# A change to a kernel

A Trainium2 kernel in raw Bass. Each change is traced through the code before it is run; then its result is given, and at the end why.

## The inputs

From the reference program:

~~~python
D_MODEL = 1024
BATCH = 1
SEQ = 256
DEPTH = 2
DEC_BATCH = 1
DEC_SEQ = 256
PAST_LEN = 128
D_FF = 2816
CONF_WIDTH = D_MODEL
CONF_KERNEL = 31
SSD_EXPAND = 2
SSD_INNER = SSD_EXPAND * D_MODEL
SSD_HEAD_DIM = 64
SSD_HEADS = SSD_INNER // SSD_HEAD_DIM
SSD_GROUPS = 8
SSD_STATE = 128
SSD_CONV = 5
SSD_CHUNK = 128
SSD_CONV_DIM = SSD_INNER + 2 * SSD_GROUPS * SSD_STATE
N_IN = 2 * CONF_WIDTH + SSD_INNER + SSD_CONV_DIM + 2 * SSD_HEADS + 2 * D_MODEL
EPS = 1e-6
kernel_name = "hybrid_conformer_ssd_gated_encoder"
_drawn_inputs = setup_inputs
def setup_inputs(seed: int = 0) -> dict:
    key = jax.random.key(seed)
    ks = jax.random.split(key, 32)
    f32 = jnp.float32
    nrm = lambda k, shape, s: jax.random.normal(k, shape, f32) * s
    gain = lambda k, shape: 1.0 + 0.02 * jax.random.normal(k, shape, f32)
    u_dt = jax.random.uniform(ks[20], (DEPTH, 2, SSD_HEADS), f32)
    dt0 = jnp.exp(u_dt * (math.log(0.1) - math.log(0.001)) + math.log(0.001))
    dt_bias = dt0 + jnp.log(-jnp.expm1(-dt0))
    A_log = jnp.log(jax.random.uniform(ks[21], (DEPTH, 2, SSD_HEADS), f32, minval=1.0, maxval=16.0))
    return {
        "x_prompt": jax.random.normal(ks[0], (BATCH, SEQ, D_MODEL), f32),
        "x_sample": jax.random.normal(ks[1], (DEC_BATCH, DEC_SEQ, D_MODEL), f32),
        "ffn1_norm": gain(ks[2], (DEPTH, D_MODEL)),
        "ffn1_w_up": nrm(ks[3], (DEPTH, D_MODEL, 2 * D_FF), D_MODEL ** -0.5),
        "ffn1_w_down": nrm(ks[4], (DEPTH, D_FF, D_MODEL), D_FF ** -0.5),
        "mix_norm": gain(ks[5], (DEPTH, D_MODEL)),
        "w_in": nrm(ks[6], (DEPTH, D_MODEL, N_IN), D_MODEL ** -0.5),
        "gate_bias": nrm(ks[7], (DEPTH, 2 * D_MODEL), 0.02),
        "conf_dw_w": nrm(ks[8], (DEPTH, CONF_KERNEL, CONF_WIDTH), CONF_KERNEL ** -0.5),
        "conf_dw_b": nrm(ks[9], (DEPTH, CONF_WIDTH), 0.02),
        "conf_ln_g": gain(ks[10], (DEPTH, CONF_WIDTH)),
        "conf_ln_b": nrm(ks[11], (DEPTH, CONF_WIDTH), 0.02),
        "conf_w_out": nrm(ks[12], (DEPTH, CONF_WIDTH, D_MODEL), CONF_WIDTH ** -0.5),
        "ssd_conv_w": nrm(ks[13], (DEPTH, SSD_CONV, SSD_CONV_DIM), SSD_CONV ** -0.5),
        "ssd_conv_b": nrm(ks[14], (DEPTH, SSD_CONV_DIM), 0.02),
        "ssd_dt_bias": dt_bias,
        "ssd_A_log": A_log,
        "ssd_D": 1.0 + 0.1 * jax.random.normal(ks[15], (DEPTH, SSD_HEADS), f32),
        "ssd_norm": gain(ks[16], (DEPTH, SSD_INNER)),
        "ssd_w_out": nrm(ks[17], (DEPTH, SSD_INNER, D_MODEL), SSD_INNER ** -0.5),
        "w_o": nrm(ks[18], (DEPTH, D_MODEL, D_MODEL), D_MODEL ** -0.5),
        "ffn2_norm": gain(ks[19], (DEPTH, D_MODEL)),
        "ffn2_w_up": nrm(ks[22], (DEPTH, D_MODEL, 2 * D_FF), D_MODEL ** -0.5),
        "ffn2_w_down": nrm(ks[23], (DEPTH, D_FF, D_MODEL), D_FF ** -0.5),
        "final_norm": gain(ks[24], (D_MODEL,)),
    }
def setup_inputs(seed=0):
    import zlib
    import numpy as np
    out = dict(_drawn_inputs(seed))
    spreads = {}
    factors = {'ffn1_norm': 4.079,
     'gate_bias': 8.0,
     'conf_dw_b': 3.501,
     'conf_ln_g': 27.127,
     'conf_ln_b': 28.727,
     'ssd_conv_b': 2.752,
     'ssd_norm': 19.461,
     'ffn2_norm': 5.839,
     'final_norm': 8.164}
    for name, (base, spread) in spreads.items():
        noise = np.random.default_rng([zlib.crc32(name.encode()), seed]).standard_normal(out[name].shape)
        drawn = base * np.exp(spread * noise) if base else spread * noise
        out[name] = __import__('jax').numpy.asarray(drawn.astype(out[name].dtype))
    for name, factor in factors.items():
        out[name] = (out[name] * factor).astype(out[name].dtype)
    return out
~~~

## The kernel

This version passes the check below. Parts that the changes do not touch are left out, as marked.

~~~python
from contextlib import ExitStack
import concourse.bass as bass
from concourse import mybir
F32 = mybir.dt.float32
F32R = mybir.dt.float32r
ALU = mybir.AluOpType
ACT = mybir.ActivationFunctionType
P = 128
RING = 4
AHEAD = 3
EPS = 1e-6
BIG = 1e9
HEAD = 64
HPG = 4
TAPS = 5
def trunk(nc, io):
    x_prompt, x_sample = io["x_prompt"], io["x_sample"]
    SEQ, DM = x_prompt.shape[1:]
# ... lines 19 to 22 left out
    T = 2 * SEQ
    KD = DM // P
    FT = FF // P
    NG = KD
    XT_ = 2 * KD
    NH = NG * HPG
    GF = HPG * HEAD
    NC = T // P
# ... lines 31 to 39 left out
    PARTS = [(0, 8), (8, 8), (16, FT - 16)]
# ... lines 41 to 59 left out
    NCONST = 11 + 3 * DEPTH
    ND, NA = 20, 4
    NB = NC // 2
# ... lines 63 to 68 stand in the diff
    W_IN, W_CONF, W_SSD, W_O = (kview(io[n]) for n in ("w_in", "conf_w_out", "ssd_w_out", "w_o"))
    with ExitStack() as ctx:
        def sb(name, shape, dt=F32, at=ctx):
            return at.enter_context(nc.sbuf_tensor(name, shape, dt))
        def sem(name):
            return ctx.enter_context(nc.semaphore(name))
# ... lines 75 to 81 stand in the diff
        dtbA = sb("dtbA", [2 * NH, 2, DEPTH])
# ... lines 83 to 95 stand in the diff
        ulo = sb("ulo", [P, KD, T], F32R)
        whi = sb("whi", [P, RING, 8 * P], F32R)
        wlo = sb("wlo", [P, RING, 8 * P], F32R)
# ... lines 99 to 104 left out
        never = sb("never", [P, 2, P], F32R)
        with ExitStack() as s0:
            stage = sb("stage", [P, DEPTH * 5, P], at=s0)
            x_tm = sb("x_tm", [P, NC, DM], at=s0)
            dall = sb("dall", [P, DEPTH, NH], at=s0)
            neverf = sb("neverf", [P, 2, P], at=s0)
        with ExitStack() as s5:
            o_tm = sb("o_tm", [P, NC, DM], at=s5)
# ... lines 113 to 120 stand in the diff
            du = sb("du", [2 * NH, T], at=s2)
            dl = sb("dl", [2 * NH, T], at=s2)
            dc = sb("dc", [2 * NH, T], at=s2)
# ... lines 124 to 130 stand in the diff
            M = sb("M", [P, 2, 2, HPG, 2, P], at=s3)
        ga = sb("ga", [P, KD, T])
        with ExitStack() as s3:
            mixer_even = mixer_tiles(s3, 0)
        hhi = sb("hhi", [P, KD, T], F32R)
        hlo = sb("hlo", [P, KD, T], F32R)
        with ExitStack() as s1:
            fa = sb("fa", [P, 2, T], at=s1)
            fb = sb("fb", [P, 2, T], at=s1)
        with ExitStack() as s3:
# ... lines 141 to 148 stand in the diff
        mtmp = sb("mtmp", [P, 2, T])
        mu = sb("mu", [P, T])
        with ExitStack() as s4:
            yraw = sb("yraw", [P, 4, T], at=s4)
        cv = sb("cv", [P, KD, T])
        mixer = (mixer_even, mixer_odd)
        near, far = (uhi, ulo), (hhi, hlo)
        def first_of(L):
            return far if L % 2 else near
# ... lines 158 to 161 left out
        bank = [ctx.enter_context(nc.psum_tensor(f"bank{i}", [P, 512], F32)) for i in range(8)]
        pool_passed, pe_passed, dve_passed = (sem(n) for n in "pool_passed pe_passed dve_passed".split())
        raw_in = [sem(f"raw_in{i}") for i in range(RING)]
        yr_in = [sem(f"yr_in{i}") for i in range(4)]
        hi_ready, lo_ready, slab_done = (
            sem(n) for n in "hi_ready lo_ready slab_done".split())
        consts_in, const_made, const_fix, x_in, prm_ps, prm2_ready, negA_exp, negA_ready = (
            sem(n) for n in "consts_in const_made const_fix x_in prm_ps prm2_ready negA_exp negA_ready".split())
        prm_ready, x_ps, x_done = (
            sem(n) for n in "prm_ready x_ps x_done".split())
        sq_ready, sq_added, stat_mm, lnr, r_ready, nt_ready, nhi_ready, u_ready, a_read, nm_hi, nm_lo, raw_out, tgs_ready, gate_mul = (
# ... lines 173 to 182 stand in the diff
            sem(n) for n in "conv_tap mid_tap bc_ready z_ready zcopied xt_ps sc_ps xt_ready sc_ready".split())
        seg_ps, e_ready, m_added, m_ready, y_ps, gate_mid, gated, xd_ready = (
            sem(n) for n in "seg_ps e_ready m_added m_ready y_ps gate_mid gated xd_ready".split())
        gsq, gsq_sum, gst_ps, gln, gr_ready, y2_ready, y_out = (
            sem(n) for n in "gsq gsq_sum gst_ps gln gr_ready y2_ready y_out".split())
        cw_ready, unit_tap_done, unit_done, c_out = (
            sem(n) for n in "cw_ready unit_tap_done unit_done c_out".split())
        yhi_ready, y_split, gate_ready, mix_b = (
            sem(n) for n in "yhi_ready y_split gate_ready mix_b".split())
        cv_in, cv_sum, mu_ps, mu_ready, d_ready, lsq, lsum, lst_ps, lln, lr_ready, n_ready, ns_ready = (
            sem(n) for n in "cv_in cv_sum mu_ps mu_ready d_ready lsq lsum lst_ps lln lr_ready n_ready ns_ready".split())
        chi_ready, c_split, ya_mid, mix_ready, mhi_ready, m_split = (
            sem(n) for n in "chi_ready c_split ya_mid mix_ready mhi_ready m_split".split())
        gb_in, fin_ps, fin_ready, fin_stat, fin_ln, fin_r, out_lo, out_hi, out_done = (
            sem(n) for n in "gb_in fin_ps fin_ready fin_stat fin_ln fin_r out_lo out_hi out_done".split())
        block = ctx.enter_context(nc.Block())
        XL = 2 * KD * len(PARTS) + KD
        X_WO = KD * len(PARTS)
        TAP_SLICES = [(0, 8), (8, 14), (14, 18), (18, 23), (23, 25), (25, 25), (25, 29), (29, DWK)]
        C_EARLY = 5
        Y_SLICES = [(), (0, 1), (2, 3), (), (4, 5), (6, 7), (), ()]
# ... lines 204 to 209 stand in the diff
        def stage_rows(row, n, block):
            return stage[row:row + n, :, :].rearrange("r (l b) p -> r l b p", b=5)[:, :, block, :]
# ... lines 212 to 218 left out
        def _(sp):
# ... lines 220 to 224 left out
            for r in range(2):
                src = (x_prompt, x_sample)[r].rearrange("b (c p) d -> p (b c) d", p=P)
# ... lines 227 to 270 left out
            sp.wait_ge(out_done, 16 * NC)
        @block.gpsimd
        def _(pool):
            g_ = nc.gpsimd
            for free, n in ((lo_ready, RING), (slab_done, RING), (sq_added, 1), (ab_free, 2), (pad_ready, 2), (cv_ready, 2), (z_ready, 2),
                            (y_split, 4), (ya_mid, 2)):
                pool.sem_inc(free, n)
# ... lines 278 to 304 stand in the diff
                    pool.dma_start(y_dram[g * 2 - 4:g * 2 - 2].rearrange("k p t -> p k t"), yz[:, :, :]).then_inc(y_out, 16)
                if ssd:
                    pool.wait_ge(unit_done, U + 1)
                    pool.sem_inc(pool_passed, 1)
                    pool.dma_start(c_dram[:, g - 1:g].rearrange("r o p t -> p (r o) t"),
                                   vp[:, U % 2, :, HALO:HALO + SEQ]).then_inc(c_out, 16)
            for L in range(DEPTH):
# ... lines 312 to 317 stand in the diff
                g_.memset(xpad[:, :, :, :], 0.0).then_inc(pad_zero, 1)
# ... lines 319 to 334 stand in the diff
                pool.wait_ge(y_out, (L * NG + NG) * 16)
                for k in range(XT_):
                    if k == 4:
                        group(L, NG + 1, False, True)
                    if k == XT_ - 2:
                        pool.wait_ge(y_out, (L * NG + NG) * 16 + 16)
                    pool.wait_ge(y_split, L * XT_ + k + 1)
                    pool.sem_inc(pool_passed, 1)
                    pool.dma_start(yraw[:, k % 4, :], y_dram[k]).then_inc(yr_in[k % 4], 16)
                pool.wait_ge(c_out, (L * NG + NG) * 16 + 16)
# ... lines 345 to 353 left out
        def _(act):
            a_ = nc.scalar
            def split(s4, q):
                t = q + AHEAD
                act.wait_ge(raw_in[t % RING], s4 * 16 + 16 * (t // RING + 1))
                act.wait_ge(slab_done, s4 * 4 + (t + 1))
                a_.activation(whi[:, t % RING, :], wraw[:, t % RING, :], ACT.Copy).then_inc(hi_ready, 1)
# ... lines 361 to 375 left out
            for b, name in ((1, "conf_dw_w"), (3, "ssd_conv_w")):
                src = io[name].rearrange("l k (t p) -> (k t) l p", p=P)
                a_.dma_start(stage_rows(0, P, b), src[0:P]).then_inc(consts_in, 16)
                a_.dma_start(stage_rows(0, src.shape[0] - P, b + 1), src[P:]).then_inc(consts_in, 16)
            a_.dma_start(dall[:, :, :], io["ssd_D"].unsqueeze(0).broadcast_to([P, DEPTH, NH])).then_inc(consts_in, 16)
            for l in range(DEPTH):
# ... lines 382 to 388 stand in the diff
                act.wait_ge(prm_ps, 2 * l + 1)
# ... lines 390 to 396 stand in the diff
                rows = slice(half * HEAD, (half + 1) * HEAD)
                a_.activation(dskip[rows, :].rearrange("p (l t) -> p l t", l=DEPTH), dall[rows, :, half:NH:2], ACT.Copy).then_inc(prm2_ready, 1)
            a_.activation(negA[:, :], dtbA[:, 1, :], ACT.Exp).then_inc(negA_exp, 1)
            for t in range(AHEAD):
                act.wait_ge(raw_in[t], 16)
                a_.activation(whi[:, t, :], wraw[:, t, :], ACT.Copy).then_inc(hi_ready, 1)
            act.wait_ge(prm2_ready, 2 * DEPTH + 4)
            def high(N, k):
                a_.activation(operand_of(N)[0][:, k, :], xf[:, k, :], ACT.Copy, scale=gain(N, k)).then_inc(nhi_ready, 1)
# ... lines 406 to 426 left out
            def ffn(L, f, base):
                N = L * 3 + 2 * f
# ... lines 429 to 454 left out
            def dt_steps(L, t):
                if t == 0:
                    act.wait_ge(dt_dve, L * ND + 2)
                    a_.activation(de[:, :], dx[:, :], ACT.Abs).then_inc(dt_act, 1)
                    act.wait_ge(dt_act, L * NA + 1)
                    a_.activation(de[:, :], de[:, :], ACT.Exp, scale=-1.0).then_inc(dt_act, 1)
                if t == 2:
                    act.wait_ge(dt_dve, L * ND + 3)
                    a_.activation(dl[:, :], du[:, :], ACT.Ln).then_inc(dt_act, 1)
                if t == 3:
                    act.wait_ge(dt_dve, L * ND + 11)
                    a_.activation(dl[:, :], dl[:, :], ACT.Ln).then_inc(dt_act, 1)
                if t == 4:
                    act.wait_ge(dtr_ps, L + 1)
                    a_.activation(aT[:, :, :], bank[6][:, 0:2 * T // 4].rearrange("p (c x) -> p c x", c=NC), ACT.Copy).then_inc(dtr_ev, 1)
                if t == 5:
                    act.wait_ge(rt_ps, L + 1)
                    for b in range(2):
# ... lines 473 to 509 stand in the diff
                        need(act, y_ps, H * 2 - 2 + r + 1)
                    if e in (0, 2):
                        dst, src = M[:, r, e // 2, :, e // 2, :], bank[2 + 2 * e]
                    elif e in (1, 3):
                        dst, src = bank[1 + 2 * e][:, :].rearrange("p (h i) -> p h i", h=HPG), bank[1 + 2 * e]
                    else:
                        dst, src = M[:, r, e - 4, :, 5 - e, :], bank[2 + 4 * (e - 4)]
                    a_.activation(dst, src[:, :].rearrange("p (h i) -> p h i", h=HPG), ACT.Exp).then_inc(e_ready, 1)
                for t in range(8):
                    if t == 0:
                        if norm:
                            act.wait_ge(gated, n * NB + NB)
# ... lines 522 to 524 left out
                        if ssd:
                            conv_silu(H, 2)
                            conv_silu(H, 3)
                            act.wait_ge(z_ready, H * 2 + 4)
                            need(act, gated, H * NB)
                            for j in range(2):
# ... lines 531 to 538 stand in the diff
                    if slabs and not ssd and t < 2:
                        step(t)
                        if t == 0:
                            need(act, v_ready, G)
                        a_.activation((tg if t == 0 else znew[:, 0])[:, :], bank[t][:, :], ACT.Copy).then_inc(raw_out, 1)
                    if slabs and not ssd and t == 2:
                        act.wait_ge(tgs_ready, L + 1)
                        a_.activation(tg[:, :], tg[:, :], ACT.Tanh, scale=0.5).then_inc(tg_ready, 1)
# ... lines 547 to 566 left out
                    if ssd and t == 4:
                        act.wait_ge(y_out, H * 16 + 16)
                        for j in range(2):
                            a_.activation(yz[:, j, :], bc[:, 2 + j, :], ACT.Copy,
                                          scale=dskip[:, L * XT_ + g * 2 + (j - 2):L * XT_ + g * 2 + (j - 1)]).then_inc(xd_ready, 1)
                    if slabs and 2 <= t < 6:
# ... lines 573 to 582 left out
                        a_.activation(bc[:, j, :], bank[t % 2][:, :], ACT.Identity, scale=prm[:, mid:mid + 1],
                                      bias=prm[:, P_CB + col:P_CB + col + 1]).then_inc(mid_tap, 1)
                        a_.activation(xpad[:, t % 2, :, 2:2 + SEQ], bank[t % 2][:, :].rearrange("p (r t) -> p r t", r=2),
                                      ACT.Copy).then_inc(pad_ready, 1)
                    if ssd and t in (1, 3):
                        for e in range(4):
                            decay(t // 2, e)
# ... lines 590 to 597 stand in the diff
                            act.wait_ge(v_ready, G + 1)
                        if t == 6 and ssd:
                            act.wait_ge(zcopied, G * 2)
                        a_.activation(znew[:, t - 6, :], bank[t % 2][:, :], ACT.Silu).then_inc(z_ready, 1)
                    if slabs and t >= 6:
# ... lines 603 to 605 left out
            def y_hi(L, k):
                act.wait_ge(yr_in[k % 4], L * (XT_ // 4 * 16) + 16 * (k // 4 + 1))
                half = (second_of(L), first_of(L))[k // KD]
                a_.activation(half[0][:, k % KD, :], yraw[:, k % 4, :], ACT.Copy).then_inc(yhi_ready, 1)
            for L in range(DEPTH):
                ffn(L, 0, 0)
                norm_root(L * 3 + 1)
                dt_steps(L, 0)
                for k in range(KD):
                    act.wait_ge(nt_ready, L * KD + k + 1)
                    if k < KD - 1:
# ... lines 617 to 623 stand in the diff
                    if t == 0:
                        act.wait_ge(dt_act, L * NA + NA)
                    a_.activation(mix[:, t, :], bank[t % 2][:, :], ACT.Tanh, scale=0.5,
                                  bias=hbias[:, KD + t:KD + t + 1]).then_inc(gate_ready, 1)
                def gate_a(t):
                    a_.activation(ga[:, t, :], bank[t % 2][:, :], ACT.Tanh, scale=0.5,
# ... lines 630 to 681 left out
        def _(dve):
            v_ = nc.vector
            def split(s4, q):
                t = q + AHEAD
                dve.wait_ge(hi_ready, s4 * 4 + (t + 1))
                v_.tensor_tensor(wlo[:, t % RING, :], wraw[:, t % RING, :], f32(whi[:, t % RING, :]), ALU.subtract).then_inc(lo_ready, 1)
# ... lines 688 to 734 left out
            def low(N, k):
# ... lines 736 to 739 left out
            def ffn(L, f, base):
                N = L * 3 + 2 * f
# ... lines 742 to 747 left out
                if f == 0:
                    src = prm2[:, bass.ds(L, 1), :]
# ... lines 750 to 784 left out
            def dt_steps(L, t):
# ... lines 786 to 791 left out
                if t == 2:
# ... lines 793 to 804 left out
                    v_.tensor_tensor(dx[:, :], dx[:, :], dc[:, :], ALU.add).then_inc(dt_dve, 1)
                    dve.wait_ge(dt_dve, d0 + 9)
                    dve.wait_ge(dt_act, L * NA + 3)
                    v_.tensor_tensor(dtf[:, 0, :], dx[:, :], dl[:, :], ALU.add).then_inc(dt_dve, 1)
                    dve.wait_ge(dt_dve, d0 + 10)
                    v_.tensor_scalar(dl[:, :], dtf[:, 0, :], 1e-37, None, ALU.max).then_inc(dt_dve, 1)
                    v_.tensor_scalar(dtf[:, 1, :], dtf[:, 0, :], negA[:, L:L + 1], None, ALU.mult).then_inc(dt_dve, 1)
                if t == 5:
                    dve.wait_ge(dt_act, L * NA + 4)
                    dve.wait_ge(rt_ps, L + 1)
                    for b in range(2):
# ... lines 816 to 825 stand in the diff
                            last = 0 if d else P - 1
# ... lines 827 to 840 stand in the diff
                v_.tensor_tensor(lo[:, k % KD, :], yraw[:, k % 4, :], f32(hi[:, k % KD, :]), ALU.subtract).then_inc(y_split, 1)
            def group(L, g, slabs, ssd, norm, gate=False):
                G = L * NG + g
# ... lines 844 to 850 stand in the diff
                    if k == 0:
                        need(dve, unit_tap_done, U * DWK)
                        w = prm[:, P_DW:P_CW].rearrange("p (k t) -> p k t", t=KD)[:, :, tile:tile + 1]
                        v_.tensor_scalar(cwg[:, :].unsqueeze(2), w, 0.5, None, ALU.mult).then_inc(cw_ready, 1)
                        dve.wait_ge(cw_ready, U + 1)
                        dve.wait_ge(v_ready, U + 1)
                        dve.wait_ge(pad_zero, L * 2 + 2)
# ... lines 858 to 866 left out
                def conv_tap_of(j, k):
                    col = [g + 2 * KD, g + 3 * KD, g * 2, g * 2 + 1][j]
                    dst = bc[:, j, :].rearrange("p (r t) -> p r t", r=2)
                    src = xpad[:, j % 2, :, k:k + SEQ]
# ... lines 871 to 899 left out
                for t in range(8):
# ... lines 901 to 929 left out
                                                    op0=ALU.mult, op1=ALU.mult).then_inc(y2_ready, 1)
                    if ssd and t in (3, 5):
# ... lines 932 to 944 stand in the diff
                    if g == NG + 1:
                        for k in Y_SLICES[t]:
                            y_lo(L, k)
                    if t == 7 and ssd:
                        dve.wait_ge(unit_tap_done, U * DWK + DWK)
                        v_.tensor_tensor(vp[:, U % 2, :, HALO:HALO + SEQ], cacc[:, 0, :].rearrange("p (r t) -> p r t", r=2),
                                         cacc[:, 1, :].rearrange("p (r t) -> p r t", r=2), ALU.add).then_inc(unit_done, 1)
            def conf_low(L, k):
                dve.wait_ge(chi_ready, L * KD + k + 1)
# ... lines 954 to 960 stand in the diff
                dt_steps(L, 0)
                for k in range(KD):
                    v_.scalar_tensor_tensor(out=tn[:, k, :], in0=xf[:, k, :], scalar=gain(L * 3 + 1, k),
                                            in1=rbc[:, :], op0=ALU.mult, op1=ALU.mult).then_inc(nt_ready, 1)
                for k in range(KD):
                    dve.wait_ge(nm_hi, L * KD + k + 1)
                    v_.tensor_tensor(lo[:, k, :], tn[:, k, :], f32(hi[:, k, :]), ALU.subtract).then_inc(nm_lo, 1)
# ... lines 968 to 1031 left out
        def _(pe):
            t_ = nc.tensor
            def three(out, slot, k0, nk, hi, lo, start, stop, at=0):
                for k in range(nk):
                    w = slice((k0 + k) * P, (k0 + k + 1) * P)
                    for a, b in ((whi, hi), (whi, lo), (wlo, hi)):
                        ins = t_.matmul(out, a[:, slot, w], b[:, at + k, :], start=start and k == 0 and a is whi and b is hi,
                                        stop=stop and k == nk - 1 and a is wlo)
                return ins
# ... lines 1041 to 1047 stand in the diff
                    pe.wait_ge(x_done, m - 1)
                for c in range(NC):
                    ins = t_.transpose(bank[m % 2][:, chunk(c)], x_tm[:, c, m * P:(m + 1) * P], ident[:, :])
# ... lines 1051 to 1081 left out
            def ffn(L, f, base):
                N = L * 3 + 2 * f
# ... lines 1084 to 1117 left out
            def dt_steps(L, t):
                if t == 4:
                    pe.wait_ge(dt_dve, L * ND + 12)
                    pe.sem_inc(pe_passed, 1)
                    for c in range(NC):
                        ins = t_.transpose(bank[6][:, c * 2 * NH:(c + 1) * 2 * NH], dtf[:, 1, chunk(c)], ident[0:2 * NH, 0:2 * NH])
                    ins.then_inc(dtr_ps, 1)
                if t == 5:
                    pe.wait_ge(dtr_ev, L + 1)
                    for c in range(NC):
                        ins = t_.matmul(bank[2 + c // 2][0:2 * NH, (c % 2) * 2 * P:(c % 2 + 1) * 2 * P], aT[:, c, :],
                                        ul[:, :, :].rearrange("p d i -> p (d i)"), start=True, stop=True)
                    ins.then_inc(rt_ps, 1)
            def group(L, g, slabs, ssd, norm, gate=None):
# ... lines 1132 to 1155 stand in the diff
                        for c in range(2):
                            for half in range(2):
                                h = 2 * j + half
                                ins = t_.matmul(bank[4 + r][half * HEAD:(half + 1) * HEAD, j * SEQ:(j + 1) * SEQ],
                                                xT[:, 2 * r + c, h * HEAD:(h + 1) * HEAD],
# ... lines 1161 to 1171 left out
                for t in range(8):
# ... lines 1173 to 1204 left out
                    if t == 1 and norm:
                        pe.wait_ge(gsq_sum, n + 1)
                        if ssd:
                            pe.wait_ge(sc_ready, H * 2 + 1)
# ... lines 1209 to 1217 stand in the diff
                    if t == 3 and ssd:
                        seg_diag(1)
                    if t == 4 and ssd:
# ... lines 1221 to 1223 left out
                        pe.wait_ge(sc_ready, H * 2 + 2)
# ... lines 1225 to 1280 left out
def kernel(**inputs):
# ... lines 1282 to 1287 left out
    for name in _INS:
        a = _np.ascontiguousarray(inputs[name])
        arrays[f"in_{name}"] = a
        io[name] = nc.dram_tensor(f"in_{name}", a.shape, _mybir.dt.from_np(a.dtype), kind="ExternalInput").ap()
    for i, name in enumerate(("x_prompt", "x_sample")):
        a = arrays[f"in_{name}"]
        io[f"out_{i}"] = nc.dram_tensor(f"out_{i}", a.shape, _mybir.dt.from_np(a.dtype), kind="ExternalOutput").ap()
# ... lines 1295 to 1297 left out
~~~

## The check

Each version is built for the chip and then run in the instruction-level simulator with its race detector on. The run must end, and the outputs must be finite and agree with the reference within bounds. A version can fail by a data race, a semaphore race, a deadlock, NaN or inf, wrong values, a read of memory that it has not written, or a refusal by the build. The simulator fills memory that was never written with NaN and refuses most reads of bytes that still belong to an earlier tile.

## Change 1, to the kernel above

~~~diff
--- before.py
+++ after.py
@@ -63,6 +63,13 @@
     EPR, EPG = 6, 12
     c_dram = nc.dram_tensor("conv_spill", [2, KD, P, SEQ], F32, kind="Internal").ap()
     y_dram = nc.dram_tensor("y_spill", [XT_, P, T], F32, kind="Internal").ap()
+    KINDS, RW = 4, 4 * HPG * P
+    r_dram = nc.dram_tensor("r_image", [2 * KINDS, NH, RW + P], F32, kind="Internal").ap()
+    l_dram = nc.dram_tensor("l_image", [2 * KINDS, NH, 8 * P], F32, kind="Internal").ap()
+    r_diag = r_dram[:, :, 0:RW].rearrange("k h (c w) -> k h c w", c=4)[:, :, :, 0:P]
+    r_rows = r_dram.rearrange("k (g h) w -> k g (h w)", h=HPG)[:, :, 0:HPG * RW].rearrange("k g (h c w) -> k g h c w", h=HPG, c=2)
+    l_rows = l_dram.rearrange("k (g h) (c w) -> k g h c w", h=HPG, c=2)
+    l_own = l_dram.rearrange("k h (c a w) -> k h c a w", c=2, a=2)
     kview = lambda w: w.rearrange("l (k p) f -> p (l k) f", p=P)
     W_UP = [kview(io["ffn1_w_up"]), kview(io["ffn2_w_up"])]
     W_DOWN = [kview(io["ffn1_w_down"]), kview(io["ffn2_w_down"])]
@@ -75,7 +82,6 @@
         ident = sb("ident", [P, P])
         ones = sb("ones", [P, P])
         identr = sb("identr", [P, P], F32R)
-        selm = sb("selm", [P, NH])
         prm2 = sb("prm2", [P, DEPTH, NPRM])
         prm = sb("prm", [P, NPRM])
         dskip = sb("dskip", [P, DEPTH * XT_])
@@ -83,13 +89,13 @@
         negA = sb("negA", [2 * NH, DEPTH])
         hbias = sb("hbias", [P, 2 * KD])
         eps_t = sb("eps_t", [P, 1])
-        line_up = sb("line_up", [P, 104])
+        line_up = sb("line_up", [P, 136])
         def mixer_tiles(at, n):
             tiles = [sb(f"{name}{n}", shape, at=at) for name, shape in (("tg", [P, T]), ("bc", [P, 4, T]), ("znew", [P, 2, T]))]
             with ExitStack() as early:
                 tn = sb(f"tn{n}", [P, KD, T], at=early)
-            return (*tiles, sb(f"xT{n}", [P, NC, GF], at=at), sb(f"R{n}", [P, 2, 2, HPG, P], F32R, at=at),
-                    sb(f"SC{n}", [P, NC, SEQ], at=at), sb(f"LX{n}", [P, NC, P], F32R, at=at), tn)
+            return (*tiles, sb(f"xT{n}", [P, NC, GF], at=at), sb(f"RB{n}", [P, 2, 2, HPG * P], F32R, at=at),
+                    sb(f"SC{n}", [P, NC, SEQ], at=at), tn)
         with ExitStack() as s6:
             mixer_odd = mixer_tiles(s6, 1)
         uhi = sb("uhi", [P, KD, T], F32R)
@@ -113,8 +119,15 @@
             gb = sb("gb", [P, DM], at=s5)
             r_tm = sb("r_tm", [P, NC], at=s5)
         with ExitStack() as s2:
-            wd_raw = sb("wd_raw", [P, 8, P], at=s2)
-            wd_hi = sb("wd_hi", [P, 8, P], F32R, at=s2)
+            with ExitStack() as s2a:
+                wd_raw = sb("wd_raw", [P, 8, P], at=s2a)
+            qhi = sb("qhi", [2 * NH, 2, 2, P], F32R, at=s2)
+            qlo = sb("qlo", [2 * NH, 2, 2, P], F32R, at=s2)
+            with ExitStack() as s2b:
+                wd_hi = sb("wd_hi", [P, 8, P], F32R, at=s2b)
+            dlo = sb("dlo", [2 * NH, 2, 2, P], F32R, at=s2)
+            dxlo = sb("dxlo", [2 * NH, NB, P], F32R, at=s2)
+            wd_pad = sb("wd_pad", [P, NB, P], at=s2)
             wd_lo = sb("wd_lo", [P, 8, P], F32R, at=s2)
             dx = sb("dx", [2 * NH, T], at=s2)
             de = sb("de", [2 * NH, T], at=s2)
@@ -124,7 +137,7 @@
             dtf = sb("dtf", [2 * NH, 2, T], at=s2)
             aT = sb("aT", [P, NC, 2 * NH], at=s2)
             dcx = sb("dcx", [2 * NH, NB, P], at=s2)
-            dhi = sb("dhi", [2 * NH, NC, P], F32R, at=s2)
+            dhi = sb("dhi", [2 * NH, 2, 2, P], F32R, at=s2)
             dxhi = sb("dxhi", [2 * NH, NB, P], F32R, at=s2)
         mix = sb("mix", [P, KD, T])
         with ExitStack() as s3:
@@ -141,8 +154,8 @@
             yz = sb("yz", [P, 2, T], at=s3)
             xpad = sb("xpad", [P, 2, 2, SEQ + TAPS - 1], at=s3)
             zcur = sb("zcur", [P, 2, T], at=s3)
-            Q = sb("Q", [P, 2, NC, P], F32R, at=s3)
-            Lr = sb("Lr", [P, 2, NC, P], F32R, at=s3)
+            spare = sb("spare", [P, NC, 2, P], at=s3)
+            LB = sb("LB", [P, 2, 2, 2, P], F32R, at=s3)
             cacc = sb("cacc", [P, 2, T], at=s3)
             vp = sb("vp", [P, 2, 2, SEQ + 2 * HALO], at=s3)
             cwg = sb("cwg", [P, DWK], at=s3)
@@ -173,10 +186,11 @@
             sem(n) for n in "sq_ready sq_added stat_mm lnr r_ready nt_ready nhi_ready u_ready a_read nm_hi nm_lo raw_out tgs_ready gate_mul".split())
         ab_free, fa_ready, silu_ready, h_ready, hhi_ready, hlo_ready = (
             sem(n) for n in "ab_free fa_ready silu_ready h_ready hhi_ready hlo_ready".split())
-        wd_in, wd_hi_ready, wd_lo_ready, dt_ps, dt_dve, dt_act, dtr_ps, dtr_ev, rt_ps, q_hi, d_hi = (
-            sem(n) for n in "wd_in wd_hi_ready wd_lo_ready dt_ps dt_dve dt_act dtr_ps dtr_ev rt_ps q_hi d_hi".split())
-        q_ready, l_hi, l_ready, ones_set, rs_ready = (
-            sem(n) for n in "q_ready l_hi l_ready ones_set rs_ready".split())
+        wd_in, wd_hi_ready, wd_lo_ready, dt_ps, dt_dve, dt_act, dtr_ps, dtr_ev, rt_ps, q_hi, q_ready, d_hi, d_lo = (
+            sem(n) for n in "wd_in wd_hi_ready wd_lo_ready dt_ps dt_dve dt_act dtr_ps dtr_ev rt_ps q_hi q_ready d_hi d_lo".split())
+        image_zero, image_set, image_fill, hi_out, lo_out = (
+            sem(n) for n in "image_zero image_set image_fill hi_out lo_out".split())
+        seg_in = [sem(f"seg_in{i}") for i in range(2)]
         tg_ready, v_ready, v_out, pad_zero, pad_ready, cv_ready = (
             sem(n) for n in "tg_ready v_ready v_out pad_zero pad_ready cv_ready".split())
         conv_tap, mid_tap, bc_ready, z_ready, zcopied, xt_ps, sc_ps, xt_ready, sc_ready = (
@@ -204,6 +218,18 @@
         f32 = lambda ap: ap.bitcast(F32)
         chunk = lambda c: slice(c * P, (c + 1) * P)
         request = lambda r: slice(r * SEQ, (r + 1) * SEQ)
+        def seg_rows(c, d):
+            return slice((2 * c + d) * NH, (2 * c + d) * NH + KINDS * HPG)
+        def by_chunk(tile, d):
+            return f32(tile[d * NH:(d + 1) * NH, :, :, :]).rearrange("h c r i -> h c (r i)")
+        def by_pair(tile, d):
+            return f32(tile[d * NH:(d + 1) * NH, :, :, :]).rearrange("h c r i -> h (c r) i")
+        def l_to(kind, d):
+            return l_own[d * KINDS + kind, :, :, 0, :]
+        def x_to(kind, d):
+            return l_own[d * KINDS + kind, :, 1 - d, 1, :]
+        def x_from(tile, d):
+            return f32(tile[d * NH:(d + 1) * NH, :, :]).rearrange("h r i -> h (r i)")
         def need(engine, semaphore, n):
             if n > 0:
                 engine.wait_ge(semaphore, n)
@@ -278,27 +304,33 @@
             g_.memset(ident[:, :], 0.0).then_inc(const_made, 1)
             g_.memset(ones[:, :], 1.0).then_inc(const_made, 1)
             g_.memset(ul[:, :, :], 1.0).then_inc(const_made, 1)
-            g_.memset(selm[:, :], 0.0).then_inc(const_made, 1)
             g_.memset(eps_t[:, :], EPS).then_inc(const_made, 1)
-            pool.wait_ge(const_made, 5)
+            pool.wait_ge(const_made, 4)
             g_.affine_select(out=ident[:, :], in_=ident[:, :], compare_op=ALU.not_equal, fill=1.0, base=0,
                              pattern=[[-1, P]], channel_multiplier=1).then_inc(const_fix, 1)
             g_.affine_select(out=ul[:, 0, :], in_=ul[:, 0, :], compare_op=ALU.is_ge, fill=0.0, base=0,
                              pattern=[[1, P]], channel_multiplier=-1).then_inc(const_fix, 1)
             g_.affine_select(out=ul[:, 1, :], in_=ul[:, 1, :], compare_op=ALU.is_ge, fill=0.0, base=0,
                              pattern=[[-1, P]], channel_multiplier=1).then_inc(const_fix, 1)
-            for q in range(P // NH):
-                pool.wait_ge(const_fix, 3 + q)
-                pool.sem_inc(pool_passed, 1)
-                g_.affine_select(out=selm[:, :], in_=selm[:, :], compare_op=ALU.not_equal, fill=1.0, base=-q * NH,
-                                 pattern=[[-1, NH]], channel_multiplier=1).then_inc(const_fix, 1)
-            pool.wait_ge(const_fix, 7)
+            pool.wait_ge(const_fix, 3)
             g_.tensor_scalar(neverf[:, :, :], ul[:, :, :], -1.0, BIG, ALU.add, ALU.mult).then_inc(const_fix, 1)
             for row, name, free in ((0, "ffn1_norm", v_out), (KD, "mix_norm", y_out), (2 * KD, "ffn2_norm", c_out)):
                 g_.dma_start(stage_rows(row, KD, 0), io[name].rearrange("l (t p) -> t l p", p=P)).then_inc(free, 16)
+            def seg_load(L, g):
+                H = L * NG + g
+                RB = mixer[L % 2][4]
+                need(pool, seg_ps, (H - 1) * EPG)
+                for c in range(2):
+                    for d in range(2):
+                        rows, kinds = seg_rows(c, d), slice(d * KINDS, (d + 1) * KINDS)
+                        pool.sem_inc(pool_passed, 1)
+                        pool.dma_start(f32(RB[rows, H % 2, :, :]).rearrange("p r w -> p (r w)"), r_rows[kinds, g, :, c, :]).then_inc(seg_in[H % 2], 16)
+                        pool.dma_start(f32(LB[rows, H % 2, :, :, :]).rearrange("p a r i -> p (a r i)"), l_rows[kinds, g, :, c, :]).then_inc(seg_in[H % 2], 16)
             def group(L, g, ssd, norm):
                 G = L * NG + g
                 U, n = G - 1, G - 2
+                if 2 <= g < NG:
+                    seg_load(L, g)
                 if norm:
                     pool.wait_ge(y2_ready, n * 2 + 2)
                     pool.sem_inc(pool_passed, 1)
@@ -312,6 +344,19 @@
                 pool.wait_ge(prm2_ready, 2 * DEPTH + 4)
                 pool.wait_ge(x_done, L * XL + KD)
                 pool.sem_inc(pool_passed, 1)
+                if L == 0:
+                    g_.memset(cv[:, 1, :], 0.0).then_inc(image_zero, 1)
+                    pool.wait_ge(image_zero, 1)
+                    pool.sem_inc(pool_passed, 1)
+                    pool.dma_start(r_dram.rearrange("k h w -> (k h w)").rearrange("(p n f) -> p n f", p=P, f=SEQ),
+                                   cv[:, 1:2, 0:SEQ].broadcast_to([P, 2 * KINDS * NH * (RW + P) // (P * SEQ), SEQ])).then_inc(image_fill, 16)
+                    pool.dma_start(l_dram.rearrange("k h w -> (k h w)").rearrange("(p n f) -> p n f", p=P, f=P),
+                                   ones[:, :].unsqueeze(1).broadcast_to([P, 2 * KINDS * NH * 8 // P, P])).then_inc(image_set, 16)
+                    pool.wait_ge(image_fill, 16)
+                    for d in range(2):
+                        for kind in range(2, KINDS):
+                            pool.sem_inc(pool_passed, 1)
+                            pool.dma_start(r_diag[d * KINDS + kind], ones[0:NH, :].unsqueeze(1).broadcast_to([NH, 4, P])).then_inc(image_set, 16)
                 pool.dma_start(wd_raw[:, :, :], W_IN[:, bass.ds(L * KD, KD), C_DT:C_DT + P]).then_inc(wd_in, 16)
                 pool.wait_ge(x_done, L * XL + X_WO + 1)
                 pool.sem_inc(pool_passed, 1)
@@ -319,16 +364,22 @@
                 pool.wait_ge(pad_zero, L * 2 + 1)
                 pool.sem_inc(pool_passed, 1)
                 g_.memset(vp[:, :, :, :], 0.0).then_inc(pad_zero, 1)
-                pool.wait_ge(pad_zero, L * 2 + 2)
-                pool.sem_inc(pool_passed, 1)
-                g_.memset(f32(Q[2 * NH:P, :, :, :]), 1.0).then_inc(ones_set, 1)
-                pool.wait_ge(ones_set, L * 3 + 1)
-                pool.sem_inc(pool_passed, 1)
-                g_.memset(f32(Lr[0:2 * NH, :, :, :]), 1.0).then_inc(ones_set, 1)
-                pool.wait_ge(ones_set, L * 3 + 2)
-                pool.wait_ge(x_done, L * XL + X_WO + KD)
-                pool.sem_inc(pool_passed, 1)
-                g_.memset(f32(mixer[L % 2][6][0:2 * NH, :, :]), 1.0).then_inc(ones_set, 1)
+                need(pool, seg_ps, L * NG * EPG)
+                for d in range(2):
+                    pool.wait_ge(q_ready, L * 4 + 3 + d)
+                    pool.sem_inc(pool_passed, 1)
+                    pool.dma_start(r_diag[d * KINDS + 1], by_pair(qlo, d)).then_inc(lo_out, 16)
+                pool.wait_ge(d_lo, L * 2 + 2)
+                for d in range(2):
+                    pool.sem_inc(pool_passed, 1)
+                    pool.dma_start(l_to(3, d), by_chunk(dlo, d)).then_inc(lo_out, 16)
+                    pool.dma_start(x_to(3, d), x_from(dxlo, d)).then_inc(lo_out, 16)
+                pool.wait_ge(hi_out, L * 96 + 96)
+                pool.wait_ge(lo_out, L * 96 + 96)
+                if L == 0:
+                    pool.wait_ge(image_set, 16 * 5)
+                seg_load(L, 0)
+                seg_load(L, 1)
                 for g in range(1, NG + 1):
                     group(L, g, True, g > 1)
                 pool.wait_ge(gated, (L * NG + NG) * NB)
@@ -382,7 +433,7 @@
                 for j, name in enumerate(("ssd_dt_bias", "ssd_A_log")):
                     a_.dma_start(dtbA[:, j, l:l + 1],
                                  io[name][l].rearrange("d (h o) -> (d h) o", o=1)).then_inc(consts_in, 16)
-            act.wait_ge(const_made, 5)
+            act.wait_ge(const_made, 4)
             for k in range(KD - 1):
                 square(0, 0, k)
             for l in range(DEPTH):
@@ -390,7 +441,7 @@
                 a_.activation(prm2[:, l, 0:PB], bank[2 + 2 * l][:, 0:PB], ACT.Copy).then_inc(prm2_ready, 1)
                 act.wait_ge(prm_ps, 2 * l + 2)
                 a_.activation(prm2[:, l, PB:NPRM], bank[3 + 2 * l][:, 0:NPRM - PB], ACT.Copy).then_inc(prm2_ready, 1)
-            act.wait_ge(const_fix, 8)
+            act.wait_ge(const_fix, 4)
             a_.activation(identr[:, :], ident[:, :], ACT.Copy).then_inc(prm2_ready, 1)
             a_.activation(never[:, :, :], neverf[:, :, :], ACT.Copy).then_inc(prm2_ready, 1)
             for half in range(2):
@@ -473,37 +524,31 @@
                         for d in range(2):
                             rows = slice(d * NH, (d + 1) * NH)
                             src = bank[2 + b][rows, :].rearrange("p (c d i) -> p c d i", c=2, d=2)[:, :, d, :]
-                            a_.activation(Q[rows, d, 2 * b:2 * b + 2, :], src, ACT.Copy).then_inc(q_hi, 1)
+                            a_.activation(qhi[rows, :, b, :], src, ACT.Copy).then_inc(q_hi, 1)
+                    need(act, seg_ps, L * NG * EPG)
+                    act.wait_ge(q_hi, L * 4 + 4)
+                    if L == 0:
+                        act.wait_ge(image_set, 16 * 5)
+                    for d in range(2):
+                        a_.dma_start(r_diag[d * KINDS], by_pair(qhi, d)).then_inc(hi_out, 16)
                 if t == 6:
-                    LX = mixer[L % 2][6]
                     act.wait_ge(dt_dve, L * ND + ND)
-                    a_.activation(dhi[:, :, :], dc[:, :].rearrange("p (c i) -> p c i", c=NC), ACT.Copy).then_inc(d_hi, 1)
+                    a_.activation(dhi[:, :, :, :], dc[:, :].rearrange("p (r c i) -> p c r i", r=2, c=2), ACT.Copy).then_inc(d_hi, 1)
                     a_.activation(dxhi[:, :, :], dcx[:, :, :], ACT.Copy).then_inc(d_hi, 1)
+                    act.wait_ge(d_hi, L * 2 + 2)
                     for d in range(2):
-                        rows = slice(d * NH, (d + 1) * NH)
-                        high = slice((2 + d) * NH, (3 + d) * NH)
-                        a_.activation(Lr[high, d, :, :], dc[rows, :].rearrange("p (c i) -> p c i", c=NC), ACT.Copy).then_inc(l_hi, 1)
-                        a_.activation(LX[high, d:NC:2, :], dcx[rows, :, :], ACT.Copy).then_inc(l_hi, 1)
+                        a_.dma_start(l_to(2, d), by_chunk(dhi, d)).then_inc(hi_out, 16)
+                        a_.dma_start(x_to(2, d), x_from(dxhi, d)).then_inc(hi_out, 16)
             def group(L, g, slabs, ssd, norm, gate=None):
                 G = L * NG + g
                 H, n = G - 1, G - 2
                 s4 = L * (NSLAB // 4) + g * 2 + S_GROUP // 4
-                tg, bc, znew, xT, R, SC, LX, tn = mixer[L % 2]
+                tg, bc, znew, xT, RB, SC, tn = mixer[L % 2]
                 def step(t):
                     act.wait_ge(slab_done, (s4 + t // 4) * 4 + (t % 4 + 1) + RING)
                 def conv_silu(GG, j):
                     act.wait_ge(cv_ready, GG * 4 + j + 3)
                     a_.activation(bc[:, j, :], bc[:, j, :], ACT.Silu).then_inc(bc_ready, 1)
-                def selected(r):
-                    act.wait_ge(q_hi, L * 4 + 4)
-                    act.wait_ge(q_ready, L * 4 + 4)
-                    act.wait_ge(ones_set, L * 3 + 1)
-                    need(act, seg_ps, H * EPG + r * EPR)
-                    for d in range(2):
-                        for h in range(HPG):
-                            head = (g - 1) * HPG + h
-                            a_.activation(R[:, d, :, h, :], f32(Q[:, d, 2 * r:2 * r + 2, :]), ACT.Copy,
-                                          scale=selm[:, head:head + 1]).then_inc(rs_ready, 1)
                 def decay(r, e):
                     act.wait_ge(seg_ps, H * EPG + r * EPR + e + 1)
                     if e == 0:
@@ -531,8 +576,6 @@
                                 a_.activation(zcur[:, j, :], znew[:, j, :], ACT.Copy).then_inc(zcopied, 1)
                     if slabs or gate:
                         split(s4 + t // 4, t % 4)
-                    if ssd and t == 0:
-                        selected(0)
                     if gate:
                         step(t)
                         gate(t)
@@ -590,8 +633,6 @@
                     if ssd and t in (2, 4):
                         for e in range(4, EPR):
                             decay(t // 2 - 1, e)
-                    if ssd and t == 2:
-                        selected(1)
                     if slabs and t in (6, 7):
                         step(t)
                         if t == 6:
@@ -617,7 +658,7 @@
                         act.wait_ge(a_read, L * (KD - 1) + k + 1)
                     else:
                         act.wait_ge(slab_done, L * NSLAB + S_GROUP + 2 + RING)
-                    a_.activation(first_of(L)[0][:, k, :], mixer[L % 2][7][:, k, :], ACT.Copy).then_inc(nm_hi, 1)
+                    a_.activation(first_of(L)[0][:, k, :], mixer[L % 2][6][:, k, :], ACT.Copy).then_inc(nm_hi, 1)
                 for g in range(NG):
                     group(L, g, True, g > 0, g > 1)
                 def gate_b(t):
@@ -816,10 +857,9 @@
                         for d in range(2):
                             dve.wait_ge(q_hi, L * 4 + 2 * b + d + 1)
                             rows = slice(d * NH, (d + 1) * NH)
-                            low = slice((1 - d) * NH, (2 - d) * NH)
                             cum = bank[2 + b][rows, :].rearrange("p (c d i) -> p c d i", c=2, d=2)[:, :, d, :]
-                            v_.tensor_tensor(Q[low, d, 2 * b:2 * b + 2, :], cum, f32(Q[rows, d, 2 * b:2 * b + 2, :]), ALU.subtract).then_inc(q_ready, 1)
                             tokens = slice(2 * b * P, (2 * b + 2) * P)
+                            v_.tensor_tensor(qlo[rows, :, b, :], cum, f32(qhi[rows, :, b, :]), ALU.subtract).then_inc(q_ready, 1)
                             v_.tensor_tensor(dc[rows, tokens].rearrange("p (c i) -> p c i", c=2),
                                              dl[rows, tokens].rearrange("p (c i) -> p c i", c=2), cum, ALU.subtract).then_inc(dt_dve, 1)
                             dve.wait_ge(dt_dve, d0 + 13 + 2 * (2 * b + d))
@@ -827,14 +867,9 @@
                             v_.tensor_tensor(dcx[rows, b, :], dc[rows, chunk(2 * b + d)],
                                              cum[:, d, last:last + 1].broadcast_to([NH, P]), ALU.add).then_inc(dt_dve, 1)
                 if t == 7:
-                    LX = mixer[L % 2][6]
                     dve.wait_ge(d_hi, L * 2 + 2)
-                    for d in range(2):
-                        rows = slice(d * NH, (d + 1) * NH)
-                        low = slice((3 - d) * NH, (4 - d) * NH)
-                        v_.tensor_tensor(Lr[low, d, :, :], dc[rows, :].rearrange("p (c i) -> p c i", c=NC), f32(dhi[rows, :, :]),
-                                         ALU.subtract).then_inc(l_ready, 1)
-                        v_.tensor_tensor(LX[low, d:NC:2, :], dcx[rows, :, :], f32(dxhi[rows, :, :]), ALU.subtract).then_inc(l_ready, 1)
+                    v_.tensor_tensor(dlo[:, :, :, :], dc[:, :].rearrange("p (r c i) -> p c r i", r=2, c=2), f32(dhi[:, :, :, :]), ALU.subtract).then_inc(d_lo, 1)
+                    v_.tensor_tensor(dxlo[:, :, :], dcx[:, :, :], f32(dxhi[:, :, :]), ALU.subtract).then_inc(d_lo, 1)
             def y_lo(L, k):
                 dve.wait_ge(yhi_ready, L * XT_ + k + 1)
                 hi, lo = (second_of(L), first_of(L))[k // KD]
@@ -844,7 +879,7 @@
                 H, n = G - 1, G - 2
                 s4 = L * (NSLAB // 4) + g * 2 + S_GROUP // 4
                 U, tile = H, g - 1
-                tg, bc, znew, xT, R, SC, LX, tn = mixer[L % 2]
+                tg, bc, znew, xT, RB, SC, tn = mixer[L % 2]
                 def unit_tap(k):
                     src = vp[:, U % 2, :, k:k + SEQ]
                     dst = cacc[:, k % 2, :].rearrange("p (r t) -> p r t", r=2)
@@ -932,13 +967,15 @@
                         scored(t // 2 - 1)
                     if ssd and t in (5, 7):
                         gating(t // 2 - 2)
+                    if slabs and not ssd and t == 7:
+                        dt_steps(L, t)
                     taps = range(*TAP_SLICES[t]) if ssd else ()
                     for k in range(max(len(taps), TAPS)):
                         if slabs and t >= 4 and k < TAPS and k != TAPS // 2:
                             conv_tap_of(t - 4, k)
                         if k < len(taps):
                             unit_tap(taps[k])
-                    if slabs and not ssd and t:
+                    if slabs and not ssd and 0 < t < 7:
                         dt_steps(L, t)
                     if slabs or gate:
                         split(s4 + t // 4, t % 4)
@@ -954,7 +991,7 @@
                 v_.tensor_tensor(second_of(L)[1][:, k, :], cv[:, k, :], f32(second_of(L)[0][:, k, :]), ALU.subtract).then_inc(c_split, 1)
             for L in range(DEPTH):
                 ffn(L, 0, 0)
-                tn = mixer[L % 2][7]
+                tn = mixer[L % 2][6]
                 hi, lo = first_of(L)
                 dve.wait_ge(r_ready, L * 3 + 2)
                 dve.wait_ge(x_done, L * XL + X_WO + KD)
@@ -1041,7 +1078,7 @@
             def slab(s, q, out, hi, lo, nk=8, start=True, stop=True):
                 pe.wait_ge(lo_ready, s + 1 + RING)
                 three(out, q, 0, nk, hi, lo, start, stop).then_inc(slab_done, 1)
-            pe.wait_ge(const_fix, 7)
+            pe.wait_ge(const_fix, 3)
             pe.wait_ge(x_in, 32)
             for m in range(KD):
                 if m >= 2:
@@ -1132,24 +1169,26 @@
                 G = L * NG + g
                 H, n = G - 1, G - 2
                 s = L * NSLAB + g * 8 + S_GROUP
-                tg, bc, znew, xT, R, SC, LX, tn = mixer[L % 2]
+                tg, bc, znew, xT, RB, SC, tn = mixer[L % 2]
                 hi, lo = first_of(L)
                 def heads(b):
                     return bank[b][:, :].rearrange("p (h i) -> p h i", h=HPG)
                 def seg_diag(r):
-                    pe.wait_ge(rs_ready, H * 16 + r * 8 + 8)
                     need(pe, m_added, H * 4 + r * 2)
                     need(pe, e_ready, H * EPG + r * EPR)
                     for c in range(2):
                         for d in range(2):
-                            out = heads(2 + 4 * c + d)
-                            t_.matmul(out, Lr[:, d, 2 * r + c, :], R[:, d, c, :, :], start=True, stop=False)
-                            t_.matmul(out, identr[:, :], never[:, d, :].unsqueeze(1).broadcast_to([P, HPG, P]),
+                            rows = seg_rows(c, d)
+                            t_.matmul(bank[2 + 4 * c + d][:, :], LB[rows, H % 2, 0, r, :], RB[rows, H % 2, r, :], start=True, stop=False)
+                    for c in range(2):
+                        for d in range(2):
+                            t_.matmul(heads(2 + 4 * c + d), identr[:, :], never[:, d, :].unsqueeze(1).broadcast_to([P, HPG, P]),
                                       start=False, stop=True).then_inc(seg_ps, 1)
                 def seg_cross(r):
                     for c in range(2):
                         pe.wait_ge(e_ready, H * EPG + r * EPR + 2 * c + 1)
-                        t_.matmul(heads(2 + 4 * c), LX[:, 2 * r + c, :], R[:, c, 1 - c, :, :], start=True, stop=True).then_inc(seg_ps, 1)
+                        rows = seg_rows(1 - c, c)
+                        t_.matmul(bank[2 + 4 * c][:, :], LB[rows, H % 2, 1, r, :], RB[rows, H % 2, r, :], start=True, stop=True).then_inc(seg_ps, 1)
                 def y_rows(r):
                     pe.wait_ge(m_ready, H * 4 + r * 2 + 2)
                     for j in range(2):
@@ -1209,9 +1248,7 @@
                         t_.matmul(bank[4][:, :], ones[:, :], sq[:, 0, :], start=True, stop=True).then_inc(gst_ps, 1)
                     if t == 1 and ssd:
                         pe.wait_ge(xt_ready, H * 2 + 2)
-                        pe.wait_ge(l_hi, L * 4 + 4)
-                        pe.wait_ge(l_ready, L * 4 + 4)
-                        pe.wait_ge(ones_set, L * 3 + 3)
+                        pe.wait_ge(seg_in[H % 2], (H // 2 + 1) * 8 * 16)
                         seg_diag(0)
                     if t == 2 and ssd:
                         seg_cross(0)
~~~

### Trace

1. Hunks in order.
   - DRAM images `r_image` [8,32,2176] and `l_image` [8,32,1024] with views; `selm` dropped; `line_up` 104 to 136.
   - `R`/`LX` replaced by `RB` [P,2,2,512]; s2 gains `qhi, qlo, dlo, dxlo, wd_pad`; `Q`/`Lr` replaced by `spare`/`LB`.
   - Semaphores `image_*`, `hi_out`, `lo_out`, `seg_in[2]`, `d_lo` arrive; `l_hi, l_ready, ones_set, rs_ready` leave; view helpers are added.
   - Pool: constants 5 to 4 and 7/8 to 3/4, `seg_load`, image fill, low-half stores.
   - ACT: `qhi` and `dhi` copies, stores, `selected` removed. DVE: `qlo`, `dlo`, `dxlo`, step 7 earlier. PE: 16-row matmuls, wait on `seg_in`.

2. Constants. `const_made` is raised by ident, ones, ul, eps: 4, and the printed waits say 4. `const_fix` is raised by three selects and `neverf`: 4; PE waits 3, pool 3, ACT 4. Any wait in omitted lines is not visible.

3. Does the skewed image give a block diagonal? Head h stores chunk block c4 at h*2176 + c4*512. `r_rows` reads with row pitch 2048, so it appears at c4*512 + h*128. For h=3, c4=3 the end is 6528+1536+128 = 8192, the slice's exact end. For h=0 the data ends at 1664. So row h holds its 128 values in column block h and zeros elsewhere. c4 is (c r) by `by_pair`, and the load takes c with w=1024=(r,512), matching `RB[rows, slot, r, :]`.

4. Is L consistent? `l_to(2,d)` writes [32,2,256] from `dhi` laid out (c,r,i), filled from `dc` "(r c i) -> c r i". `x_to` writes chunk 1-d, a=1. `seg_cross` reads `seg_rows(1-c, c)`, so d=c and chunk 1-c, as in the old `R[:, c, 1-c]` and `LX[:, 2*r+c]`. Kinds 0,1 are ones in L against qhi/qlo in R; kinds 2,3 are ones in R against dhi/dlo in L. The old sums are kept.

5. Is every image byte written first? r: 8*32*2176 = 557056 = 128*17*256, matching the fill. l: 262144 = 128*16*128. The source `cv[:,1,:]` is memset and waited by `image_zero`. The fill precedes the ones rows through `pool.wait_ge(image_fill, 16)`. `image_set` counts 1+4 = 5 DMAs, 80.

6. Does `l_to(3)` race with the l ones fill, as pool waits `image_set` only later? ACT waits 80 before its stores at t=5, then makes `dhi` at t=6, raising `d_hi`; DVE waits `d_hi` and raises `d_lo`; pool waits `d_lo` before that store. The order closes through that chain. The pool's kind 1 rows need only `image_fill`, and their bytes are disjoint from kinds 2 and 3.

7. Memory of `cv[:,1]`. From the common base: fa/fb end at 8192; mtmp 4096 and mu 2048 put cv at 6144, so cv[:,1] is 8192..10240. That lies beyond fb, which the running ffn uses. It meets xpad (4096..8256) and zcur (from 8256). The xpad memset follows the `image_fill` wait on the same pool stream, and zcur is written only in group 1. No collision.

8. s2 layout. qhi 0..2048 and qlo ..4096 lie over wd_raw; dlo 4096..6144, dxlo ..7168, wd_pad ..8192 over wd_hi; wd_lo 8192..12288; dx, de, du, dl, dc end at 22528, dtf 26624, aT 27648, dcx 28672, dhi 30720, dxhi 31744. This stays below 32768, where mixer_even begins. qhi is written after the dt product has consumed wd_raw's splits; dlo follows wd_hi's PE reads. M lies over 16384..32768, reaching dhi. Its first exp needs `seg_ps`, which needs `seg_in`, issued after pool's waits `hi_out` 96 and `lo_out` 96. Source reads are finished by then.

9. RB against tn. xT 4096 + RB 8192 + SC 4096 = 16384, exactly tn. `seg_load(L,0)` follows `d_lo`, which DVE raises after its `nm_lo` reads. tn is dead. LB lies under later cv planes, whose layer 0 readers end before layer 1's residual. SBUF totals: selm's 128 bytes go, line_up gains 128; spare and LB equal Q and Lr, 4096 each.

10. Counts. `hi_out`: 2+2*2 = 6 DMAs, 96 per layer. `lo_out`: 2+4 = 6, 96. `q_ready` order is b outer, d inner, so 3 covers d=0 and 4 covers d=1. `d_lo` is 2 per layer. `dt_dve` stays 12+8 = 20. `seg_in`: each load is 8 DMAs, 128; H=0 wants 128, H=2 256, H=14 1024, matching `(H//2+1)*128`.

11. Slot reuse. Loads are g=0,1 then 2..7: eight, for PE groups g+1. H=2 waits `seg_ps` 12, so H=0 has been consumed; H=15 waits 168, so H=13 is done. No two loads share a semaphore in flight. The Trainium skill warns that two DMAs in flight on one semaphore can satisfy a wait early; here PE waits for the full sum of all eight, so it is safe. In layer 1 image stores wait `seg_ps` 96, so every layer 0 image read has been consumed.

12. Deadlock? ACT in group 2 waits `y_out` 32, issued in pool group 2 after `seg_ps` 12, which PE group 1 supplies. Pool's block before group 1 needs DVE t=7 and ACT t=6 of group 0; xpad and vp memsets already precede it. DVE's earlier step 7 waits on ACT t=6, whose stores need only past values. No cycle appears.

13. Do removed waits expose PSUM? `rs_ready` implied ACT progress; `e_ready` and `m_added` still guard banks 2,3,6,7. For H=0, bank 2/3 readers from the dt step precede `q_ready` and `d_lo`, hence `seg_in`. identr and never are also behind ACT's stores.

14. PE legality. Operands start at partitions 0, 32, 64, 96 with K=16. The Trainium skill says different row tiles may not write one bank concurrently. The four diagonal matmuls use banks 2,3,6,7, and the mask matmul spans all 128 rows. Cross uses row 64 to bank 2 and row 32 to bank 6. Each bank's start comes before its own mask. No two small row tiles write one bank together.

15. DMA shapes: source [4,4,1024] against destination [16,1024]: equal element counts and leading-partition destination, but unequal ranks. Whether the builder takes this is not shown, nor is its view of a DMA through `f32(...)` into an F32R operand; the earlier memset through that view was accepted. This is the residual risk of refusal.

16. The riskiest new access is the pool's `l_to(3)` store over the ones fill, closed by ACT's `image_set` 80 wait through `d_hi` and `d_lo`. With counts and overlaps closed, the forecast is a pass.

Verdict before the run: it passes the check (chance of passing: 80 in 100).

### Result

The version passed the check. It also gave the right result on a Trainium2 chip.

## Why change 1 passed

A near version failed with a data race:

~~~text
RaceCondition: Single-core race (core 0)
WRITE(fb) without proper synchronization with prior op READ(cv) that updates image_fill to 16, but this WRITE only waited on image_fill >= 0. The prior op is SDMA packets on SWDGE queue 0 (qPoolDynamic) engines 0,1,2,3,4,5,6,7,8,9,10,11,12,13,14,15 (#3 on engine 0).
Prior Instruction I-1097 :  PL DMACopy out=[dt.float32@r_image_set:[[256, 2176], [1, 1], [1, 256]]] in=[dt.float32@cv_set:[[4096, 128], [0, 17], [1, 256]]] queue=qPoolDynamic mode=Copy oob_is_err=True cce_op=AluOpType.bypass single_packet=False ant_dge_precooked=False  update:S[image_fill]+=16
[cut]
~~~

From that version to this one:

~~~diff
--- before.py
+++ after.py
@@ -346,9 +346,9 @@
                 pool.sem_inc(pool_passed, 1)
                 if L == 0:
-                    g_.memset(cv[:, 0, :], 0.0).then_inc(image_zero, 1)
+                    g_.memset(cv[:, 1, :], 0.0).then_inc(image_zero, 1)
                     pool.wait_ge(image_zero, 1)
                     pool.sem_inc(pool_passed, 1)
                     pool.dma_start(r_dram.rearrange("k h w -> (k h w)").rearrange("(p n f) -> p n f", p=P, f=SEQ),
-                                   cv[:, 0:1, 0:SEQ].broadcast_to([P, 2 * KINDS * NH * (RW + P) // (P * SEQ), SEQ])).then_inc(image_fill, 16)
+                                   cv[:, 1:2, 0:SEQ].broadcast_to([P, 2 * KINDS * NH * (RW + P) // (P * SEQ), SEQ])).then_inc(image_fill, 16)
                     pool.dma_start(l_dram.rearrange("k h w -> (k h w)").rearrange("(p n f) -> p n f", p=P, f=P),
                                    ones[:, :].unsqueeze(1).broadcast_to([P, 2 * KINDS * NH * 8 // P, P])).then_inc(image_set, 16)
~~~

The change borrows a plane of `cv` as a source of zeros while the first `ffn` runs. From the base after `hlo`, the printed allocations put `fa` at 0..4096 and `fb` at 4096..8192. `mtmp` (4096 bytes) and `mu` (2048) put `cv` at 6144. Plane 0 is therefore 6144..8192, the upper half of `fb`; plane 1 is 8192..10240, clear of it.

The near version filled `r_dram` from `cv[:, 0:1, 0:SEQ]`. Its message names `WRITE(fb)` against `READ(cv)` by I-1097, with the write having waited only on `image_fill >= 0`. `g_.memset(cv[:, 1, :], 0.0)` and the matching source `cv[:, 1:2, 0:SEQ]` remove the shared bytes; no new wait was added.

Plane 1 still shares bytes with `xpad` (4096..8256) and `zcur` (from 8256). `pool.wait_ge(image_fill, 16)` precedes the `xpad` memset. `zcur` is first written by ACT in group 1, after ACT's group 0 wait `act.wait_ge(image_set, 16 * 5)`, which includes DMAs that Pool issues after that `image_fill` wait.

The deciding rule is from the message: a compute write over bytes that a DMA reads must be ordered after that DMA's completion. The overlap is from the code.

The trace in hindsight. The forecast was right. Step 7 decided it: it placed `cv[:,1]` at 8192..10240, beyond `fb`, the exact difference from the near version. One phrase there is false: "zcur is written only in group 1". The write stands under `ssd`, so it occurs in groups 1 to 8; group 1 is the first. The ordering of that first write was also left unstated; ACT's `image_set` wait in group 0 closes it. The pass settles step 15's doubts about unequal DMA ranks and the `f32(...)` view. The chip result agrees with step 14 for this run. Step 2 left waits in omitted lines open, and the run shows no fault from them.

To carry over. When a change borrows a slice of a tile that shares an address range with other tiles as a DMA source, compute the slice's byte range. Then check each overlapping tile's next write for a wait that covers the DMA's completion.
